# A change to a kernel

A Trainium2 kernel in raw Bass. Each change is traced through the code before it is run; then its result is given, and at the end why.

## The inputs

From the reference program:

~~~python
D_MODEL = 1024
BATCH = 1
SEQ = 2048
DEPTH = 1
DEC_BATCH = 8
DEC_SEQ = 8
PAST_LEN = 16384
PAGE_SIZE = 128
N_META = 16
HEAD_DIM = 64
ATT_HEADS = D_MODEL // HEAD_DIM
KV_HEADS = ATT_HEADS // 4
GQA_GROUP = ATT_HEADS // KV_HEADS
ATT_WIDTH = ATT_HEADS * HEAD_DIM
KV_WIDTH = KV_HEADS * HEAD_DIM
WINDOW = 128
ATT_SCALE = HEAD_DIM ** -0.5
ML_HEADS = 4
ML_WIDTH = D_MODEL
ML_DHEAD = ML_WIDTH // ML_HEADS
CHUNK = 128
ROPE_THETA = 10000.0
RMS_EPS = 1e-6
IN_WIDTHS = (ATT_WIDTH, KV_WIDTH, KV_WIDTH, ATT_WIDTH, ML_WIDTH, ML_WIDTH, ML_WIDTH, ML_WIDTH, ML_WIDTH, ML_HEADS, ML_HEADS, D_MODEL, D_MODEL)
N_IN = sum(IN_WIDTHS)
F_GATE_OFF = sum(IN_WIDTHS[:10])
kernel_name = "hybrid_swa_sink_mlstm_gated_merge_step"
_drawn_inputs = setup_inputs
def setup_inputs(seed: int = 0) -> dict:
    key = jax.random.key(seed)
    ks = jax.random.split(key, 20)
    f32 = jnp.float32
    x_prompt = jax.random.normal(ks[0], (BATCH, SEQ, D_MODEL), f32)
    x_sample = jax.random.normal(ks[1], (DEC_BATCH, DEC_SEQ, D_MODEL), f32)
    cache_win_k = jax.random.normal(ks[2], (DEPTH, DEC_BATCH, WINDOW, KV_HEADS, HEAD_DIM), f32)
    cache_win_v = jax.random.normal(ks[3], (DEPTH, DEC_BATCH, WINDOW, KV_HEADS, HEAD_DIM), f32)
    cache_meta_k = jax.random.normal(ks[4], (DEPTH, DEC_BATCH, N_META, KV_HEADS, HEAD_DIM), f32)
    cache_meta_v = jax.random.normal(ks[5], (DEPTH, DEC_BATCH, N_META, KV_HEADS, HEAD_DIM), f32)
    state_C = 0.05 * jax.random.normal(ks[6], (DEPTH, DEC_BATCH, ML_HEADS, ML_DHEAD, ML_DHEAD), f32)
    state_n = 0.1 * jnp.abs(jax.random.normal(ks[7], (DEPTH, DEC_BATCH, ML_HEADS, ML_DHEAD), f32))
    state_m = jax.random.normal(ks[8], (DEPTH, DEC_BATCH, ML_HEADS), f32)
    meta_tokens = jax.random.normal(ks[9], (N_META, D_MODEL), f32)
    g_pre = 1.0 + 0.05 * jax.random.normal(ks[10], (DEPTH, D_MODEL), f32)
    w_in = jax.random.normal(ks[11], (DEPTH, D_MODEL, N_IN), f32) * (D_MODEL ** -0.5)
    b_in = 0.02 * jax.random.normal(ks[12], (DEPTH, N_IN), f32)
    b_in = b_in.at[:, F_GATE_OFF:F_GATE_OFF + ML_HEADS].add(jnp.linspace(3.0, 6.0, ML_HEADS, dtype=f32))
    sinks = 0.5 * jax.random.normal(ks[13], (DEPTH, ATT_HEADS), f32)
    w_pa = jax.random.normal(ks[14], (DEPTH, ATT_WIDTH, D_MODEL), f32) * (ATT_WIDTH ** -0.5)
    w_pb = jax.random.normal(ks[15], (DEPTH, ML_WIDTH, D_MODEL), f32) * (ML_WIDTH ** -0.5)
    w_out = jax.random.normal(ks[16], (DEPTH, D_MODEL, D_MODEL), f32) * (D_MODEL ** -0.5)
    g_post = 1.0 + 0.05 * jax.random.normal(ks[17], (DEPTH, D_MODEL), f32)
    return {"x_prompt": x_prompt, "x_sample": x_sample,
            "cache_win_k": cache_win_k, "cache_win_v": cache_win_v,
            "cache_meta_k": cache_meta_k, "cache_meta_v": cache_meta_v,
            "state_C": state_C, "state_n": state_n, "state_m": state_m,
            "meta_tokens": meta_tokens, "g_pre": g_pre, "w_in": w_in, "b_in": b_in, "sinks": sinks,
            "w_pa": w_pa, "w_pb": w_pb, "w_out": w_out, "g_post": g_post}
def setup_inputs(seed=0):
    import zlib
    import numpy as np
    out = dict(_drawn_inputs(seed))
    spreads = {}
    factors = {'sinks': 8.0}
    for name, (base, spread) in spreads.items():
        noise = np.random.default_rng([zlib.crc32(name.encode()), seed]).standard_normal(out[name].shape)
        drawn = base * np.exp(spread * noise) if base else spread * noise
        out[name] = __import__('jax').numpy.asarray(drawn.astype(out[name].dtype))
    for name, factor in factors.items():
        out[name] = (out[name] * factor).astype(out[name].dtype)
    return out
~~~

## The kernel

This version passes the check below. Parts that the changes do not touch are left out, as marked.

~~~python
from contextlib import ExitStack
import numpy as np
import concourse.bass as bass
from concourse import mybir
F32 = mybir.dt.float32
F32R = mybir.dt.float32r
ACT = mybir.ActivationFunctionType
ALU = mybir.AluOpType
AX_X = mybir.AxisListType.X
P = 128
D = 1024
KT = D // P
# ... lines 13 to 28 left out
NT = NPT + 1
# ... lines 30 to 48 left out
LW = 512
KH = KT // 2
N_PASS = 10
ZM, H0, H1, H2, H3, GA, PA, GB, PB, OUT = range(N_PASS)
# ... lines 53 to 55 left out
NEEDED = (T3, B22, B11, B21, T2, T1, T4)
# ... lines 57 to 59 left out
N_UNIT = 4 * len(NEEDED)
# ... lines 61 to 83 left out
def pass_weight(inputs, s):
    plain = {PA: "w_pa", PB: "w_pb", OUT: "w_out"}
# ... lines 86 to 150 left out
def laid_out(inputs):
# ... lines 152 to 167 left out
    blocks = [pass_weight(inputs, p).reshape(2, KH, P, 2, LW).transpose(0, 3, 2, 1, 4).reshape(4, P, KH * LW)
# ... lines 169 to 177 left out
def split_hi(nc, k, c, col):
    nc.scalar.activation(k.w_hi[:, :, col:col + P], staged(k, c), ACT.Copy).then_inc(k.w_hi_ready, 1)
# ... lines 180 to 245 left out
def unit_source(k, v):
    s, block, kt = v // N_UNIT, NEEDED[v % N_UNIT // KH], v % KH
    src = k.l_blocks[s, RAW_OF[block]] if block in RAW_OF else k.difs_t[s, DIF_OF[block]]
    return src[:, kt * LW:(kt + 1) * LW]
EARLY_ORDER = [KH * block + kt for block in (2, 3, 0, 1, 4) for kt in range(KH)]
def weight_row(k, at, part, kt):
    if at < 2:
        return k.w_early[:, at, part, kt, :]
    if at < 6:
        return k.w_all[:, at % 2, KH * part + kt, (at // 2 - 1) * LW:(at // 2) * LW]
    return k.w_all[:, :, KH * part + kt, 2 * LW:W_COLS]
def staged_unit(k, v):
    return k.w_plain[:, :, v % KH, 2 * LW:W_COLS]
def unit_part(k, at, part, kt, n):
    row = weight_row(k, at, part, kt)
    return row if at == 6 else row.rearrange("p (t n) -> p t n", n=n)
def attention(nc, k):
    QC, KC, VC, ZC = 0, GRP * HD, GRP * HD + HD, GRP * HD + 2 * HD
    NK = NMETA + 3 * HD
    META, LOW, LATE = HD, HD + NMETA, 2 * HD + NMETA
    W = GRP * HD
    with ExitStack() as ctx:
# ... lines 268 to 296 left out
        kt = sb("kt", [P, 2, 2, NK])
# ... lines 298 to 378 left out
        def chunk_splits(a, t):
            if a == 0:
                own = {13: (0, 1), 14: (2, 3), 15: (4,)}.get(t, ())
# ... lines 382 to 391 left out
        def early_place(e):
            if e >= EARLY - KH:
                return k.w_plain[:, 1, e % KH, LW:2 * LW].rearrange("p (t n) -> p t n", n=P)
            return k.w_plain[:, e % 2, KH * (e // 2 % 2):KH * (e // 2 % 2 + 1), LW:LW + P]
# ... lines 396 to 413 left out
        def _(sp):
# ... lines 415 to 574 left out
            for q in range(4, 6):
                sp.wait_ge(k.prod, q - 3)
# ... lines 577 to 585 left out
        def _(pool):
# ... lines 587 to 590 left out
            nc.gpsimd.memset(kt[:, :, :, :], 0.0).then_inc(setup, 1)
# ... lines 592 to 687 left out
        def _(act):
# ... lines 689 to 699 left out
            def split_made(r, projected):
# ... lines 701 to 704 left out
                nc.scalar.activation(k.h_hi[:, r % 2], k.h_raw[:, r % 2], ACT.Copy).then_inc(k.h_hi_ready, 1)
# ... lines 706 to 713 left out
            nc.scalar.activation(k.w_hi[:, :, gate_cols], S["wif"][:], ACT.Copy).then_inc(gate_hi, 1)
# ... lines 715 to 723 left out
            def slot(a, t, m, u, half):
# ... lines 725 to 728 left out
                nc.scalar.activation(qt[:, :, :], p_t[:, 0:2 * P].rearrange("p (j c) -> p j c", c=P),
                                     ACT.Copy).then_inc(qt_ready, 1)
# ... lines 731 to 733 left out
                if i > NPT // 2 and x == 1:
                    act.wait_ge(pair_step, 8 * (i - 1) + 2)
                    nc.scalar.activation(k.h_raw[:, 1, 0:KH], k.h_raw[:, 1, 0:KH], ACT.Copy, scale=-1.0).then_inc(negated, 1)
                    act.wait_ge(negated, 1)
                if i and (x == 1 or x == 2 and i <= NPT // 2):
# ... lines 739 to 743 left out
                    nc.scalar.activation(sum_hi[row][:, :, :], k.h_raw[:, row], ACT.Copy).then_inc(pair_hi_ready[row], 1)
# ... lines 745 to 760 left out
                for g in range(GRP):
# ... lines 762 to 764 left out
                    nc.scalar.activation(pt[:, g, :], pbank(g)[:, 0:2 * P], ACT.Copy).then_inc(pt_ready, 1)
# ... lines 766 to 781 left out
                nc.scalar.activation(gt[:, :], gate_bank(), ACT.Copy, scale=0.5).then_inc(gt_ready, 1)
                for c in own:
                    act_split(c, a, t, m)
                for e in early_units(m):
# ... lines 786 to 793 left out
                    nc.scalar.activation(early_part(e, 0), early_place(e), ACT.Copy).then_inc(k.upper_done, 1)
# ... lines 795 to 805 left out
            def scan_step(t):
# ... lines 807 to 811 left out
                elif t == 10:
# ... lines 813 to 815 left out
                    nc.scalar.activation(rows[:, 0, :], p_o[0:MH * NT, 256:256 + P], ACT.Copy).then_inc(rows_ready, 1)
                elif t == 13:
                    act.wait_ge(scan_pe, 7)
                    nc.scalar.activation(rows[:, 1, :], p_o[0:MH * NT, 256:256 + P], ACT.Copy).then_inc(rows_ready, 1)
            def sample_softmax(a):
# ... lines 821 to 828 left out
                nc.scalar.activation(spt[:, 0, :], p_p[0][:, 0:3 * P], ACT.Copy).then_inc(smp_act, 1)
                act.wait_ge(smp_pe, n0 + 5)
                nc.scalar.activation(spt[:, 1, :], p_p[1][:, 0:3 * P], ACT.Copy).then_inc(smp_act, 1)
            all_steps(KVH, slot)
        @block.vector
        def _(dve):
# ... lines 835 to 918 left out
            def slot(a, t, m, u, half):
# ... lines 920 to 929 left out
                if tile0:
                    V.tensor_copy(kt[:, :, :, META:LOW].rearrange("p a b n -> p (a b) n"),
# ... lines 932 to 935 left out
                V.tensor_copy(kt[:, u, :, LOW:LATE], k_low.unsqueeze(1).to_broadcast([P, 2, HD]))
                V.tensor_copy(kt[:, u, 1, 0:HD], k_high).then_inc(kt_ready, 1)
# ... lines 938 to 1002 left out
            def next_keys(u):
                V.tensor_copy(kt[:, 1 - u, :, LATE:NK], p_t[:, 2 * P + HD:3 * P].unsqueeze(1).to_broadcast([P, 2, HD]))
                V.tensor_copy(kt[:, 1 - u, 0, 0:HD], p_t[:, 2 * P:2 * P + HD]).then_inc(kn_ready, 1)
# ... lines 1006 to 1099 left out
            dve.wait_ge(k.prod, 2)
# ... lines 1101 to 1105 left out
        def _(pe):
# ... lines 1107 to 1291 left out
            def scores(m, u, groups):
                for g in groups:
                    r = (g % 2) * HD
                    for e in range(2):
                        q = T.matmul(pbank(g)[e * HD:(e + 1) * HD, 0:NK], qt[r:r + HD, g // 2, e * HD:(e + 1) * HD],
                                     kt[r:r + HD, u, e, :], start=True, stop=True)
# ... lines 1298 to 1344 left out
            def first_products(qs):
                for q in qs:
# ... lines 1347 to 1353 left out
                    last.then_inc(k.prod, 1)
# ... lines 1355 to 1357 left out
N_ITEM = 1 + NPT // 2
N_SINGLE, N_PAIR = 4, 7
N_PROD = N_SINGLE + N_PAIR * (N_ITEM - 1)
Q_ALL = N_PASS * N_PROD
# ... lines 1362 to 1364 left out
P1, P6, P5, P7, P2, P3, P4 = range(7)
PAIR_BLOCK = (B11, T2, T1, T3, B21, B22, T4)
STORING = (ZM, GA, PA, GB)
SCALING = (PA, PB, OUT)
SUMMED = (PA, PB, OUT)
# ... lines 1370 to 1374 left out
TAIL = N_UNIT * PA
DIF_LEAD = 2
DIF_PLACES = [N_PROD * H0 + 6 + 3 * i for i in range(14)]
for _s, _n in ((H1, 16), (H2, 15), (H3, 15)):
    DIF_PLACES += [N_PROD * _s + 8 + i * 14 // 5 for i in range(_n)]
DIF_PLACES += [N_PROD * GA + 14 + 8 * i for i in range(4)]
DIF_AT = {c: DIF_PLACES[c - DIF_FIRST] for c in range(DIF_FIRST, N_DIF)}
DIF_NOW = {q: c for c, q in DIF_AT.items()}
def place(q):
    s, j = q // N_PROD, q % N_PROD
# ... lines 1385 to 1387 left out
def first_product(g):
    s, i = g // N_ITEM, g % N_ITEM
    return N_PROD * s + (N_SINGLE + N_PAIR * (i - 1) if i else 0)
# ... lines 1391 to 1397 left out
def split_count(q):
    return N_PROD * SUMMED.index(q // N_PROD) + q % N_PROD
# ... lines 1400 to 1403 left out
    if j in (P5, P6, P7, P3):
        return k.sh_t[i - 1, :, {P5: 1, P6: 2, P7: 0, P3: 3}[j]]
    return k.hh_t[2 * i if j == P4 else 2 * i - 1, :, 0 if j == P1 else 1]
def load_operand(eng, k, q):
    eng.dma_start(k.a_all[:, :, q % NA].bitcast(F32).rearrange("p s j n -> p s (j n)"), operand_source(k, q)).then_inc(k.op_in[q % NA], 16)
def operand_landed(q):
    return 16 * (N_PROD // NA * STREAMED.index(q // N_PROD) + q % N_PROD // NA + 1)
def pairs_before(g):
    return g - (g + N_ITEM - 1) // N_ITEM
def sums_before(g):
    i = g % N_ITEM
    return (1 + 4 * (N_ITEM - 1)) * SUMMED.index(g // N_ITEM) + (1 + 4 * (i - 1) if i else 0)
def tile_rows(g):
    i = g % N_ITEM
    return (2 * i - 1, 2 * i) if i else (0,)
def line_of(g, row):
    return 2 if is_single(g) else (0, 1 + 2 * (pairs_before(g) % 2))[row]
def row_turn(passes, g, row):
    return (N_ITEM - row) * passes.index(g // N_ITEM) + g % N_ITEM + 1 - row
def stored_count(g, row):
    n, i = STORING.index(g // N_ITEM), g % N_ITEM
    if is_single(g):
        return 16 * (n + 1)
    return 16 * ((N_ITEM - 1) * n + i) if row == 0 else 16 * ((N_ITEM - 1) // 2 * n + (i + 1) // 2)
def former_item(g, row):
    if row:
        p = pairs_before(g) - 2
        return N_ITEM * (p // (N_ITEM - 1)) + p % (N_ITEM - 1) + 1 if p >= 0 else None
    h = g - N_ITEM if is_single(g) else (g - 2 if is_single(g - 1) else g - 1)
    return h if h >= 0 else None
def turn_before(t):
    return 0 if t == 1 else (t - 2 if t > 2 else None)
def tile_number(g, row):
    return NT * (g // N_ITEM - H0) + tile_rows(g)[row]
def item_of(n):
    h, t = n // NT, n % NT
    return N_ITEM * (H0 + h) + (t + 1) // 2, (1 - t % 2 if t else 0)
def turned_at(n):
    h, t = n // NT, n % NT
    b = N_PROD * (H0 + h)
    if t < 6:
        return b + (7, 14, 17, 20, 22, 25)[t]
    return b + N_SINGLE + N_PAIR * (t // 2) + (5 if t % 2 else 2)
def scored_at(n):
    return turned_at(n) + 1
def mixed_at(n):
# ... lines 1450 to 1455 stand in the diff
SAMPLE = {mixed_at(NT * h): h for h in range(MH)}
UPDATE = {mixed_at(NT * h) + 1 + x: (h, x) for h in range(MH) for x in range(4)}
def updates_by(n):
    return n - n // NT
def lower_by_dve(v):
# ... lines 1461 to 1467 stand in the diff
def unit_split_at(v):
# ... lines 1469 to 1475 stand in the diff
    return (v - TAIL) % (2 * NW) if v >= TAIL else (v - RING) % NW
def former_unit(v):
    before = v - 2 * NW if v - 2 * NW >= TAIL else v - NW
    if v >= TAIL and v - 2 * NW < TAIL:
        before = v - NW if v < TAIL + NW else None
    return before if before is not None and before >= RING else None
def unit_landed(v):
    turns = 0
    while v is not None:
        turns, v = turns + 1, former_unit(v)
    return 16 * turns
def unit_free(v):
    s, x = v // N_UNIT, v % N_UNIT // KH
    return N_PROD * s - 6 + x if s else 0
def unit_loaded_at(v):
    s, x = v // N_UNIT, v % N_UNIT
    if s == 0:
        return -4 if x < RING + NW else unit_split_at(v) - 1
    if s >= PA:
        return N_PROD * (s - 1) + 40 + x if x < 2 * NW else unit_split_at(v) - 2
    return N_PROD * (s - 1) + 46 + x if x < NW else unit_split_at(v) - 1
SPLITS_AT, LOWERS_AT, LOADS_AT = {}, {}, {}
for _v in range(EARLY, N_UNITS):
    SPLITS_AT.setdefault(unit_split_at(_v), []).append(_v)
    LOWERS_AT.setdefault(unit_lowered_at(_v), []).append(_v)
    if _v >= RING:
        LOADS_AT.setdefault(unit_loaded_at(_v), []).append(_v)
def stream(nc, k):
    with ExitStack() as ctx:
        def sb(name, shape, dt=F32):
            return ctx.enter_context(nc.sbuf_tensor("st_" + name, shape, dt))
        def sem(name):
            return k.sem("st_" + name)
        sums = k.h_raw[:, :, :, :].rearrange("p u (s j) n -> p (u s) j n", j=KH)
        t1, t2, u2, u3 = (sb(name, [P, LW]) for name in ("t1", "t2", "u2", "u3"))
        bias = sb("bias", [P, D])
        first = k.h_raw[:, 1].rearrange("p j n -> p (j n)")
        c = sb("c", [P, 4, D + 1])
        waiting = sb("waiting", [P, NW, LW])
        small = sb("small", [P, 8])
        eps, ss, sd, rstd = small[:, 0:1], small[:, 1:3], small[:, 3:5], small[:, 5:7]
        mt = bias[:, :].rearrange("p (j n) -> p j n", n=P)
        with ExitStack() as under:
            def mb(name, shape):
                return under.enter_context(nc.sbuf_tensor("mx_" + name, shape, F32))
            z = mb("z", [P, 2, MD])
# ... lines 1522 to 1541 left out
        more_waiting = sb("more_waiting", [P, NW, LW])
        gpost, junk = e[:, 2], e[:, 3]
        bank_x, bank_y, bank_z = k.bank_first, k.bank_second, k.bank_third
# ... lines 1545 to 1547 left out
        op_in, prod = k.op_in, k.prod
# ... lines 1549 to 1555 left out
        c11_ready, c12_ready, c21_ready, c22_ready = sem("c11"), k.c12_ready, sem("c21"), sem("c22")
# ... lines 1557 to 1598 left out
        def wait_qk(eng, n):
# ... lines 1600 to 1602 left out
            else:
                eng.wait_ge(c11_ready, g + 1)
# ... lines 1605 to 1618 left out
        def operand(q):
# ... lines 1620 to 1623 left out
            return {P1: raw_block(g, 0, 0), P5: sums[:, 0], P6: sums[:, 1], P7: sums[:, 2], P3: sums[:, 3], P2: raw_block(g, 0, 1),
# ... lines 1625 to 1629 left out
        def negated(q):
            return q % N_PROD == 0
        def sums_taken(g, which):
# ... lines 1633 to 1635 left out
            if h // N_ITEM not in SUMMED:
                return N_PROD * SUMMED.index(g // N_ITEM)
            return split_count(first_product(h) + (1 if is_single(h) else (P5, P6, P7, P3)[which])) + 1
        def wait_line(eng, g, row, part):
            h = former_item(g, row)
            if h is None:
                return
            s, at = h // N_ITEM, line_of(h, row)
            if s in STORING:
                eng.wait_ge(c_out[at], stored_count(h, row))
            elif s in HEAD_PASSES:
                n = tile_number(h, row)
                if part == 0:
                    eng.wait_ge(qk_tr, n + 1)
                    eng.wait_ge(kw_ready, n + 1)
                else:
                    eng.wait_ge(tanh_ready, n + 1)
                    if n % NT:
                        eng.wait_ge(u_done, updates_by(n))
                    else:
                        eng.wait_ge(us_done, JD * NB * (n // NT + 1))
            elif s == PB:
                eng.wait_ge(mt_tr, tile_rows(h)[row] + 1)
            else:
                eng.wait_ge(scaled[row], row_turn(SCALING, h, row))
        def wait_whole(eng, g, row):
# ... lines 1662 to 1664 left out
            else:
                eng.wait_ge(c11_ready, g + 1)
# ... lines 1667 to 1673 left out
        def unit_view(v):
# ... lines 1675 to 1677 left out
            return (waiting[:, at] if at < NW else more_waiting[:, at - NW]).rearrange("p (i n) -> p i n", n=LW // 2 if slot_of(v) == 6 else P)
# ... lines 1679 to 1688 left out
        def _(sp):
            def next_operand(q):
                if q // N_PROD in STREAMED:
                    sp.wait_ge(prod, q - NA + 1)
                    load_operand(sp, k, q)
            def load_unit(v):
                s, block, kt = v // N_UNIT, NEEDED[v % N_UNIT // KH], v % KH
                if 2 * KH * s >= DIF_FIRST and block not in RAW_OF:
                    for out in dif_out:
                        sp.wait_ge(out, 16 * (KH * s + kt - DIF_FIRST // 2 + 1))
                if former_unit(v) is not None:
                    wait_unit(sp, former_unit(v))
                at = waiting_slot(v)
                if v == TAIL + NW:
                    sp.wait_ge(state_out, 16 * (MH + 2))
                    sp.wait_ge(cs_out, 16 * NB * MH)
                    for i in range(2):
                        sp.wait_ge(y_out[i], 16 * N_TILES // 2)
                sp.dma_start(waiting[:, at] if at < NW else more_waiting[:, at - NW], unit_source(k, v)).then_inc(unit_in[at], 16)
# ... lines 1708 to 1718 left out
            def load_z(n):
                h, t = n // NT, n % NT
                if n >= 2:
                    sp.wait_ge(gate_ready, n - 1)
                if h == 0:
                    row = 0 if t == 0 else 1 - t % 2
                    sp.wait_ge(c_out[line_of((t + 1) // 2, row)], stored_count((t + 1) // 2, row))
                sp.dma_start(z[:, n % 2], k.zm_t[t, :, h * MD:(h + 1) * MD]).then_inc(z_in[n % 2], 16)
            def store_y(n):
                sp.wait_ge(yt_ready, n + 1)
                j = KT + JD * (n // NT)
                sp.dma_start(k.y_t[n % NT, :, j:j + JD, :], yt[:, n % 2]).then_inc(y_out[n % 2], 16)
            def load_e(g, row):
                s, t, n = g // N_ITEM, tile_rows(g)[row], row_turn(SCALING, g, row)
                if s == OUT and g % N_ITEM > row:
                    sp.wait_ge(out_done[row], 16 * (g % N_ITEM - row))
                elif n > 1:
                    sp.wait_ge(scaled[row], n - 1)
                if s == OUT:
                    if t == 0:
                        sp.dma_start(e[S0:P, 0], k.x_sample.rearrange("b t d -> (b t) d")).then_inc(e_in[0], 16)
                    else:
                        sp.dma_start(e[:, row], k.x_prompt[0, (t - 1) * P:t * P]).then_inc(e_in[row], 16)
                else:
                    sp.wait_ge(c_out[line_of(g, row)], stored_count(g - N_ITEM, row))
                    sp.dma_start(e[:, row], (k.ga_t if s == PA else k.gb_t)[t]).then_inc(e_in[row], 16)
            def store(g, row):
                s, t, at = g // N_ITEM, tile_rows(g)[row], line_of(g, row)
                if s == ZM:
                    wait_whole(sp, g, row)
                    sp.dma_start(k.zm_t[t], c[:, at, 0:D] if g else first).then_inc(c_out[at], 16)
                elif s in GATING:
                    sp.wait_ge(tanh_done[row], row_turn(GATING, g, row))
                    sp.dma_start((k.ga_t if s == GA else k.gb_t)[t], c[:, at, 0:D]).then_inc(c_out[at], 16)
                else:
                    sp.wait_ge(scaled[row], row_turn(SCALING, g, row))
                    if s == PA:
                        sp.dma_start(k.pa_t[t], c[:, at, 0:D]).then_inc(c_out[at], 16)
                    elif t == 0:
                        sp.dma_start(k.o_y_s.rearrange("b t d -> (b t) d"), e[S0:P, row]).then_inc(out_done[row], 16)
                    else:
                        sp.dma_start(k.o_y_p[0, (t - 1) * P:t * P], e[:, row]).then_inc(out_done[row], 16)
            def mixers_of(q):
                for n in (0, 1) if q == 40 else ():
                    load_rows(n)
                if q == 44:
# ... lines 1765 to 1771 stand in the diff
                        load_rows(n)
                n = SCORE.get(q - 2)
                if n:
                    store_y(n - 1)
                if q - 3 == mixed_at(N_TILES - 1) + 2:
                    store_y(N_TILES - 1)
                s, x = q // N_PROD, q % N_PROD
                if s in HEAD_PASSES:
                    h = s - H0
                    if x in (13, 14, 15, 16):
                        i = x - 13
                        sp.wait_ge(cs_ready, JD * NB * h + 4 * i + 4)
                        for b in (i, i + NB // 2):
                            sp.dma_start(k.o_s_c[0, b, h].rearrange("(j p) e -> p j e", p=P), cs[:, b, :, 0:MD]).then_inc(cs_out, 16)
                    if x == 32 and h + 1 < MH:
                        sp.wait_ge(nout_ready, 2 * h + 1)
                        sp.wait_ge(cs_out, 16 * NB * (h + 1))
                        load_states(h + 1)
                    if h == 0 and x == 24:
                        for dst, src in ((k.o_s_wk, k.cache_win_k), (k.o_s_wv, k.cache_win_v)):
                            sp.dma_start(dst[0, :, 0:WIN - DT].rearrange("b w h d -> b (w h d)"),
                                         src[0, :, DT:WIN].rearrange("b w h d -> b (w h d)")).then_inc(shift_out, 16)
                if s - 1 in HEAD_PASSES and x == 9:
                    h = s - 1 - H0
                    sp.wait_ge(c_ready, NT * (h + 1))
                    sp.dma_start(k.o_p_c[0, 0, h].rearrange("(j p) e -> p j e", p=P),
                                 cn[:, h % 2, :, 0:MD]).then_inc(state_out, 16)
                if s == GA and x == 14:
                    sp.wait_ge(n_row, 1)
# ... lines 1801 to 1810 stand in the diff
                if x == N_PROD - 3 and s + 1 in STREAMED and s in STREAMED or q == N_PROD * PA + 12:
                    new = s + 1
                    sp.wait_ge(c11_ready, N_ITEM * (new if s in STREAMED else s))
                    load_bias(new)
                g = begun(q + 6)
                if g is not None and g // N_ITEM in (PA, PB) and g % N_ITEM == 0:
                    if g // N_ITEM == PA:
                        sp.wait_ge(state_out, 16 * (MH + 2))
                        sp.wait_ge(cs_out, 16 * NB * MH)
                        for i in range(2):
                            sp.wait_ge(y_out[i], 16 * N_TILES // 2)
                    load_e(g, 0)
                g = begun(q)
                if g is not None and (g // N_ITEM in (PA, PB) and g % N_ITEM or g == N_ITEM * OUT):
                    load_e(g, 0)
                g = ended(q - 1, 0)
                if g is not None and g // N_ITEM in STORING:
                    store(g, 0)
                mixers_of(q)
                g = ended(q - 2, 1)
                if g is not None and g // N_ITEM in STORING:
                    store(g, 1)
                g = begun(q - 2)
                if g is not None and not is_single(g) and g // N_ITEM in (PA, PB):
                    load_e(g, 1)
                if q == N_PROD * OUT + 3:
                    sp.wait_ge(merged[0], N_ITEM)
                    sp.dma_start(gpost, k.g_post.to_broadcast([P, D])).then_inc(gpost_in, 16)
                g = ended(q - 3, 0)
                if g is not None and g // N_ITEM == OUT:
                    store(g, 0)
                g = begun(q - 5)
                if g is not None and g > N_ITEM * OUT:
                    load_e(g, 0)
                g = ended(q - 5, 1)
                if g is not None and g // N_ITEM == OUT:
                    store(g, 1)
                g = begun(q - 7)
                if g is not None and g > N_ITEM * OUT:
                    load_e(g, 1)
            sp.wait_ge(out_done[0], 16 * N_ITEM)
            sp.wait_ge(out_done[1], 16 * (N_ITEM - 1))
            sp.wait_ge(c_out[2], 16 * len(STORING))
            sp.wait_ge(c_out[0], 16 * len(STORING) * (N_ITEM - 1))
            for i in (1, 3):
                sp.wait_ge(c_out[i], 16 * len(STORING) * (N_ITEM - 1) // 2)
            sp.wait_ge(shift_out, 32)
            sp.wait_ge(k.at_kv_out, 16 * KVH * (2 * NB + 4))
        @block.gpsimd
        def _(pool):
# ... lines 1861 to 1892 left out
            for q in range(Q_ALL + 8):
# ... lines 1894 to 1897 left out
                if q == N_PROD * PB:
                    for row in range(2):
                        load_pa(N_ITEM * PB + row, 0 if row == 0 else 1)
                for v in LOWERS_AT.get(q, ()):
# ... lines 1902 to 1906 left out
        def _(act):
            A = nc.scalar
            def split_operand(q):
# ... lines 1910 to 1917 left out
                if q >= NA:
                    act.wait_ge(prod, q - NA + 1)
                A.activation(k.a_all[:, 0, q % NA], operand(q), ACT.Copy, scale=-1.0 if negated(q) else 1.0).then_inc(a_hi, 1)
            def load_dif(c):
# ... lines 1922 to 1925 left out
                else:
                    act.wait_ge(c11_ready, N_ITEM)
# ... lines 1928 to 1933 left out
            def upper_unit(v):
# ... lines 1935 to 1940 left out
                if unit_free(v):
                    act.wait_ge(prod, unit_free(v))
                A.activation(unit_half(v, 0), unit_view(v), ACT.Copy).then_inc(k.upper_done, 1)
            def gate(g, row):
                wait_whole(act, g, row)
                at = line_of(g, row)
                A.activation(c[:, at, 0:D], c[:, at, 0:D], ACT.Tanh, scale=0.5).then_inc(tanh_done[row], 1)
            def mean_square(g, row):
# ... lines 1949 to 1957 left out
                A.activation(junk, c[:, line_of(g, row), 0:D], ACT.Square, accum_out=ss[:, row:row + 1]).then_inc(ss_ready, 1)
# ... lines 1959 to 1961 left out
                A.activation(sd[:, row:row + 1], ss[:, row:row + 1], ACT.Sqrt, bias=eps, scale=1.0 / D).then_inc(sd_ready, 1)
            def evict_mt(g, row):
                n = tile_rows(g)[row]
                act.wait_ge(mt_tr, n + 1)
                if n == 0:
                    act.wait_ge(c11_ready, N_ITEM * PB)
                    act.wait_ge(c12_ready, N_ITEM * PB)
                for j in range(2):
                    if n:
                        act.wait_ge(mt_out[j], 16 * n)
                    A.activation(mt[:, j * KH:(j + 1) * KH, :], bank_t[j][:, :].rearrange("p (j n) -> p j n", n=P),
                                 ACT.Copy, scale=0.5).then_inc(mt_ready, 1)
# ... lines 1974 to 1976 left out
            def load_raw(g):
                x, s, t, n = summed_number(g), g // N_ITEM, tile_rows(g)[0], len(tile_rows(g))
                if g == N_ITEM * PA:
                    act.wait_ge(state_out, 16 * (MH + 2))
                    act.wait_ge(cs_out, 16 * NB * MH)
                    for i in range(2):
                        act.wait_ge(y_out[i], 16 * N_TILES // 2)
# ... lines 1984 to 1986 left out
                if s == OUT:
                    for i in range(2):
                        act.wait_ge(mt_out[i], 16 * (t + n))
                src = {PA: k.y_t[t:t + n, :, 0:KT], PB: k.y_t[t:t + n, :, KT:2 * KT], OUT: k.m_t[t:t + n]}[s]
                act.dma_start(raw[:, x % 2, 0:n], src.rearrange("a p j n -> p a j n")).then_inc(raw_in[x % 2], 16)
            def mixer_first(q):
                n = SCORE.get(q - 1)
                if n is not None:
                    act.wait_ge(wlog_ready, n + 1)
                    A.activation(wexp[:, :], wexp[:, :], ACT.Exp).then_inc(wexp_ready, 1)
                n = TURN.get(q - 1)
                if n is None:
                    return
                h, t = n // NT, n % NT
                act.wait_ge(qk_tr, n + 1)
                if n:
                    act.wait_ge(s_done, n)
                    act.wait_ge(qat_ready, n)
                A.activation(qkt[:, :, :], p_t[:, :].rearrange("p (j c) -> p j c", c=P), ACT.Copy).then_inc(qkt_ready, 1)
                if n:
                    act.wait_ge(u_done, updates_by(n - 1))
                    if n % NT == 1:
                        act.wait_ge(kwz_ready, NB // 2 * (h + 1))
                        act.wait_ge(um_done, h + 1)
                wait_qk(act, n)
                A.activation(kw[:, :], c[:, line(n), MD:2 * MD], ACT.Copy, scale=k.wl_col[:, h, t:t + 1]).then_inc(kw_ready, 1)
                if t == 0:
                    act.wait_ge(const_in[1], 16)
                    act.wait_ge(kw_ready, n + 1)
                    if h:
                        act.wait_ge(us_done, JD * NB * h)
                    for b in range(NB // 2):
                        A.activation(kwz[:, b, :], kw[:, :], ACT.Copy, scale=seqpair[:, b:b + 1]).then_inc(kwz_ready, 1)
            def mixer_second(q):
                n = TURN.get(q - 1)
                if n is not None:
                    wait_ov(act, n)
                    act.wait_ge(z_in[n % 2], 16 * (n // 2 + 1))
                    if n:
                        act.wait_ge(y_ready, n)
                    A.activation(to[:, :], c[:, line(n), 2 * MD:3 * MD], ACT.Tanh, scale=0.5)
                    A.activation(tz[:, :], z[:, n % 2], ACT.Tanh, scale=0.5).then_inc(tanh_ready, 1)
                n = SCORE.get(q - 1)
                if n:
                    transposed_y(n - 1)
                if q - 1 == mixed_at(N_TILES - 1) + 2:
                    transposed_y(N_TILES - 1)
            def transposed_y(n):
                act.wait_ge(y_tr, n + 1)
                if n >= 2:
                    act.wait_ge(y_out[n % 2], 16 * (n // 2))
                A.activation(yt[:, n % 2], p_s[:, 0:2 * P].rearrange("p (j c) -> p j c", c=P), ACT.Copy, scale=0.25).then_inc(yt_ready, 1)
            for v in SPLITS_AT[-3]:
                upper_unit(v)
            for q in range(-3, Q_ALL + 8):
                if 0 < q <= Q_ALL:
                    s, i, j = place(q - 1)
                    m = pairs_before(N_ITEM * s + i)
                    if i and j == P1 and s not in STREAMED:
# ... lines 2046 to 2055 stand in the diff
                    store_dif(DIF_NOW[q - DIF_LEAD])
                mixer_first(q)
                if q + 3 < Q_ALL:
                    split_operand(q + 3)
                mixer_second(q)
                for row in range(2):
                    g = ended(q - row, row)
                    if g is not None and g // N_ITEM in GATING:
                        gate(g, row)
                    g = ended(q - 2 * row, row)
                    if g is not None and g // N_ITEM == OUT:
                        mean_square(g, row)
                    g = ended(q - 3 - 3 * row, row)
                    if g is not None and g // N_ITEM == PB:
                        evict_mt(g, row)
                if q >= 0:
                    for v in SPLITS_AT.get(q, ()):
                        upper_unit(v)
                for ahead in (7, 9):
                    g = begun(q + ahead)
                    if g is not None and g // N_ITEM in SUMMED and ahead == (7 if g % N_ITEM == 1 else 9):
                        load_raw(g)
        @block.vector
        def _(dve):
            V = nc.vector
            V.memset(c[:, :, D:D + 1], 1.0).then_inc(ones_set, 1)
            def split_operand(q):
                if q // N_PROD in STREAMED:
                    return
                dve.wait_ge(a_hi, split_count(q) + 1)
                hi = k.a_all[:, 0, q % NA].bitcast(F32)
                if negated(q):
                    V.scalar_tensor_tensor(out=k.a_all[:, 1, q % NA], in0=operand(q), scalar=-1.0, in1=hi,
                                           op0=ALU.mult, op1=ALU.subtract).then_inc(a_lo, 1)
                else:
                    V.tensor_tensor(k.a_all[:, 1, q % NA], operand(q), hi, ALU.subtract).then_inc(a_lo, 1)
            def lower_unit(v):
                dve.wait_ge(k.upper_done, v + 1)
                V.tensor_tensor(unit_half(v, 1), unit_view(v), unit_half(v, 0).bitcast(F32),
                                ALU.subtract).then_inc(lower_done_dve, 1)
            def scale_row(g, row, cols):
                dve.wait_ge(e_in[row], 16 * row_turn(SCALING, g, row))
                V.scalar_tensor_tensor(out=c[:, line_of(g, row), cols], in0=e[:, row, cols], scalar=1.0, in1=c[:, line_of(g, row), cols],
                                       op0=ALU.add, op1=ALU.mult).then_inc(scaled[row], 1)
            def merge_row(g, row):
                at, n = line_of(g, row), row_turn((PB,), g, row)
                dve.wait_ge(scaled[row], row_turn(SCALING, g, row))
# ... lines 2103 to 2109 left out
            def bias_of(s):
                return k.h_raw[:, 0].rearrange("p j n -> p (j n)") if s == ZM else bias[:, :]
            def evict_single(g, j):
                s = g // N_ITEM
                bank, ready = (bank_z, c11_ready) if j == 3 else (bank_x, c12_ready)
                cols = slice(0, LW) if j == 3 else slice(LW, D)
                if g == 0 and j == 1:
                    return
                wait_line(dve, g, 0, 0 if j == 3 else 1)
                if s in STREAMED:
                    wait_bias(s)
                    V.tensor_tensor(c[:, 2, cols] if g else first[:, cols], bank[:, :], bias_of(s)[:, cols], ALU.add).then_inc(ready, 1)
                elif s == OUT:
                    V.tensor_copy(c[:, 2, cols], bank[:, :]).then_inc(ready, 1)
                else:
                    dve.wait_ge(e_in[0], 16 * row_turn(SCALING, g, 0))
                    V.scalar_tensor_tensor(out=c[:, 2, cols], in0=e[:, 0, cols], scalar=1.0, in1=bank[:, :],
                                           op0=ALU.add, op1=ALU.mult).then_inc(ready, 1)
                    if j == 3:
                        dve.wait_ge(c11_ready, g + 1)
                        dve.wait_ge(c12_ready, g + 1)
                        dve.sem_inc(scaled[0], 1)
                        if s == PB:
                            merge_row(g, 0)
            def evict_pair(g, j):
                s, m = g // N_ITEM, pairs_before(g)
                if j == P1 and s in STREAMED:
                    dve.wait_ge(c21_ready, m)
                    dve.wait_ge(u3_ready, m)
                    wait_bias(s)
                    V.tensor_tensor(t2[:, :], bank_x[:, :], bias_of(s)[:, LW:D], ALU.add).then_inc(t2_ready, 1)
                    V.tensor_tensor(t1[:, :], bank_x[:, :], bias_of(s)[:, 0:LW], ALU.add).then_inc(t1_ready, 1)
                elif j == P6:
                    if s in STREAMED:
                        dve.wait_ge(t2_ready, STREAMED.index(s) * (N_ITEM - 1) + g % N_ITEM)
                    else:
                        dve.wait_ge(t1_ready, m + 1)
                    dve.wait_ge(c12_ready, g)
                    V.tensor_tensor(u2[:, :], bank_y[:, :], t2[:, :] if s in STREAMED else t1[:, :], ALU.add).then_inc(u2_ready, 1)
                elif j == P7:
                    dve.wait_ge(c22_ready, m)
                    V.tensor_tensor(u3[:, :], bank_y[:, :], t2[:, :] if s in STREAMED else t1[:, :], ALU.add).then_inc(u3_ready, 1)
                    wait_line(dve, g, 1, 1)
                    dve.wait_ge(u3_ready, m + 1)
                    V.tensor_tensor(c[:, line_of(g, 1), LW:D], bank_z[:, :], u3[:, :], ALU.add).then_inc(c22_ready, 1)
                elif j == P2:
# ... lines 2156 to 2162 stand in the diff
                elif j == P3:
                    wait_line(dve, g, 0, 1)
                    dve.wait_ge(u2_ready, m + 1)
                    V.tensor_tensor(c[:, 0, LW:D], bank_z[:, :], u2[:, :], ALU.add).then_inc(c12_ready, 1)
                    if s in (PA, PB):
                        dve.wait_ge(c11_ready, g + 1)
                        dve.wait_ge(c12_ready, g + 1)
                        scale_row(g, 0, slice(LW, D))
                        if s == PB:
                            merge_row(g, 0)
                elif j == P4:
                    wait_line(dve, g, 1, 0)
                    dve.wait_ge(t1_ready, m + 1)
                    V.tensor_tensor(c[:, line_of(g, 1), 0:LW], bank_y[:, :], t1[:, :], ALU.add).then_inc(c21_ready, 1)
            def make_sums(g, which):
                n = sums_before(g)
                if g == N_ITEM * PA and which == 0:
                    for out in dif_out:
                        dve.wait_ge(out, 16 * ((N_DIF - DIF_FIRST) // 2))
                if which == 0 or is_single(g):
                    wait_raw(dve, g)
                if is_single(g):
                    if which == 0:
                        dve.wait_ge(a_lo, sums_taken(g, 0))
                        V.tensor_tensor(sums[:, 0], raw_block(g, 0, 0), raw_block(g, 0, 1), ALU.add).then_inc(sums_ready, 1)
                elif which == 0:
                    dve.wait_ge(a_lo, sums_taken(g, 0))
                    V.tensor_tensor(sums[:, 0], raw_block(g, 1, 0), raw_block(g, 1, 1), ALU.add).then_inc(sums_ready, 1)
                    dve.wait_ge(sums_ready, n + 1)
                    dve.wait_ge(a_lo, sums_taken(g, 1))
                    V.tensor_tensor(sums[:, 1], sums[:, 0], raw_block(g, 0, 0), ALU.subtract).then_inc(sums_ready, 1)
                else:
                    dve.wait_ge(a_lo, sums_taken(g, 2))
                    V.tensor_tensor(sums[:, 2], raw_block(g, 0, 0), raw_block(g, 1, 0), ALU.subtract).then_inc(sums_ready, 1)
                    dve.wait_ge(sums_ready, n + 2)
                    dve.wait_ge(a_lo, sums_taken(g, 3))
                    V.tensor_tensor(sums[:, 3], raw_block(g, 0, 1), sums[:, 1], ALU.subtract).then_inc(sums_ready, 1)
            def norm_row(g, row):
                n, at = tile_rows(g)[row] + 1, line_of(g, row)
                dve.wait_ge(sd_ready, n)
                if turn_before(n - 1) is not None:
                    dve.wait_ge(normed, turn_before(n - 1) + 1)
                if n == 1:
                    dve.wait_ge(gpost_in, 16)
                V.reciprocal(rstd[:, row:row + 1], sd[:, row:row + 1]).then_inc(rstd_ready, 1)
                dve.wait_ge(rstd_ready, n)
# ... lines 2209 to 2292 left out
            for q in range(-3, Q_ALL + 8):
                if 0 < q <= Q_ALL:
                    s, i, j = place(q - 1)
                    g = N_ITEM * s + i
                    if i or j in (1, 3):
                        dve.wait_ge(prod, q)
# ... lines 2299 to 2302 left out
                h = META.get(q - 1)
                if h is not None:
                    meta(h)
                n = MIX.get(q - 1)
                if n is not None:
                    outputs(n)
                n = SCORE.get(q - 1)
# ... lines 2310 to 2321 left out
                n = TURN.get(q - 1)
                if n is not None:
                    queries(n)
                n = SCORE.get(q - 1)
# ... lines 2326 to 2329 left out
                if q == N_PROD * GA + 13:
# ... lines 2331 to 2333 left out
                if g is not None and g // N_ITEM in (PA, PB):
# ... lines 2335 to 2338 left out
                for row in range(2):
                    g = ended(q - 2 - 3 * row, row)
                    if g is not None and g // N_ITEM == OUT:
                        norm_row(g, row)
                for v in LOWERS_AT.get(q if q != 4 else -3, ()) if q >= 0 else ():
# ... lines 2344 to 2346 left out
        def _(pe):
# ... lines 2348 to 2359 left out
            def product(q):
# ... lines 2361 to 2369 left out
                if not i:
                    bank, fresh = bank_x if j < 2 else bank_z, j in (0, 2)
                    if j == 0:
                        pe.wait_ge(c11_ready, g)
                    if j == 2:
                        pe.wait_ge(c12_ready, g)
                else:
                    bank = {P1: bank_x, P2: bank_x, P5: bank_z, P3: bank_z, P6: bank_y, P7: bank_y, P4: bank_y}[j]
                    fresh = j in (P1, P5, P6)
                    if j == P1:
                        pe.wait_ge(c12_ready if is_single(g - 1) else c11_ready, g)
                    elif j == P5:
                        pe.wait_ge(c11_ready if is_single(g - 1) else c12_ready, g)
                    elif j == P6:
                        pe.wait_ge(c21_ready, m)
                    elif j == P2:
# ... lines 2386 to 2406 left out
                last.then_inc(prod, 1)
# ... lines 2408 to 2487 left out
            for q in range(N_SINGLE, Q_ALL):
# ... lines 2489 to 2493 left out
                if q in TURN:
                    turn(TURN[q])
# ... lines 2496 to 2499 left out
                if q == mixed_at(N_TILES - 1) + 2:
                    y_transposed(N_TILES - 1)
                if q == N_PROD * GA + 11:
                    pe.wait_ge(qkt_ready, N_TILES)
# ... lines 2504 to 2511 left out
def hybrid_layer(nc, k):
    with ExitStack() as ctx:
# ... lines 2514 to 2527 left out
        k.difs_t = nc.dram_tensor("difs_t", [N_PASS, 4, P, KH * LW], F32).ap()
# ... lines 2529 to 2538 left out
        k.op_in, k.prod, k.h_projected = [sem(f"op_in{i}") for i in range(NA)], sem("prod"), sem("h_projected")
        k.bank_first, k.bank_second, k.bank_third = (ctx.enter_context(nc.psum_tensor(f"bank_{name}", [P, 512], F32))
# ... lines 2541 to 2550 left out
        k.w_early = sb("w_early", [P, 2, 2, KH, LW], F32R)
# ... lines 2552 to 2555 left out
        k.spare = sb("spare", [P, LW])
# ... lines 2557 to 2641 left out
~~~

## The check

Each version is built for the chip and then run in the instruction-level simulator with its race detector on. The run must end, and the outputs must be finite and agree with the reference within bounds. A version can fail by a data race, a semaphore race, a deadlock, NaN or inf, wrong values, a read of memory that it has not written, or a refusal by the build. The simulator fills memory that was never written with NaN and refuses most reads of bytes that still belong to an earlier tile.

## Change 1, to the kernel above

~~~diff
--- before.py
+++ after.py
@@ -1450,6 +1450,7 @@
     return turned_at(n) + 2
 N_TILES = MH * NT
 TURN = {turned_at(n): n for n in range(N_TILES)}
+NEEDS_ROWS = {turned_at(n) - (4 if n % NT >= 6 else 2): n for n in range(N_TILES)}
 SCORE = {scored_at(n): n for n in range(N_TILES)}
 MIX = {mixed_at(n): n for n in range(N_TILES)}
 META = {scored_at(NT * h) + 1: h for h in range(MH)}
@@ -1461,7 +1462,7 @@
     s, kt = v // N_UNIT, v % KH
     if s == 0:
         return v >= EARLY and kt % 2 == 1
-    return kt != 3 if s < PA else True
+    return True
 def lower_counts(v):
     by_dve = sum(lower_by_dve(x) for x in range(v))
     return v - by_dve, by_dve
@@ -1469,7 +1470,7 @@
     s, x = v // N_UNIT, v % N_UNIT
     if s == 0:
         return -3 if x < EARLY + KH else 5 + (x - EARLY - KH) // 2
-    return N_PROD * s - 6 + (x * 2 // 5 if s == OUT else x // 3 if s >= PA else x // 2)
+    return N_PROD * s - 6 + (x // 3 if s >= PA else x // 2)
 def unit_lowered_at(v):
     return unit_split_at(v) + (1 if v >= TAIL else 0)
 def waiting_slot(v):
@@ -1765,7 +1766,7 @@
                     sp.dma_start(lmask[:, :, :], k.c_lmask).then_inc(const_in[0], 16)
                     sp.dma_start(seqpair[:, :], k.c_seqpair).then_inc(const_in[1], 16)
                     load_states(0)
-                n = TURN.get(q + 2)
+                n = NEEDS_ROWS.get(q)
                 if n is not None:
                     load_z(n)
                     if n >= 2:
@@ -1801,10 +1802,14 @@
                     sp.dma_start(k.o_s_n[0].rearrange("b h d -> (b h) d"), nrow[0:NB * MH, :]).then_inc(state_out, 16)
                     sp.dma_start(k.o_p_n[0, 0], nrow[NB * MH:, :]).then_inc(state_out, 16)
             for q in range(-4, Q_ALL + 8):
+                for v in LOADS_AT.get(q, ()):
+                    if v < TAIL:
+                        load_unit(v)
                 if 6 <= q + LOADED_AHEAD < Q_ALL:
                     next_operand(q + LOADED_AHEAD)
                 for v in LOADS_AT.get(q, ()):
-                    load_unit(v)
+                    if v >= TAIL:
+                        load_unit(v)
                 if q < 0:
                     continue
                 s, x = q // N_PROD, q % N_PROD
@@ -2046,10 +2051,6 @@
                         act.wait_ge(prod, q)
                         act.wait_ge(c21_ready, m)
                         A.activation(t1[:, :], bank_x[:, :], ACT.Copy).then_inc(t1_ready, 1)
-                    if i and j == P2 and s == OUT:
-                        act.wait_ge(prod, q)
-                        wait_line(act, N_ITEM * s + i, 0, 0)
-                        A.activation(c[:, 0, 0:LW], bank_x[:, :], ACT.Copy).then_inc(c11_ready, 1)
                 if q + DIF_LEAD in DIF_NOW:
                     load_dif(DIF_NOW[q + DIF_LEAD])
                 if q - DIF_LEAD in DIF_NOW:
@@ -2156,7 +2157,9 @@
                     wait_line(dve, g, 0, 0)
                     if s in STREAMED:
                         V.tensor_tensor(c[:, 0, 0:LW], bank_x[:, :], bias_of(s)[:, 0:LW], ALU.add).then_inc(c11_ready, 1)
-                    elif s != OUT:
+                    elif s == OUT:
+                        V.tensor_copy(c[:, 0, 0:LW], bank_x[:, :]).then_inc(c11_ready, 1)
+                    else:
                         dve.wait_ge(e_in[0], 16 * row_turn(SCALING, g, 0))
                         V.scalar_tensor_tensor(out=c[:, 0, 0:LW], in0=e[:, 0, 0:LW], scalar=1.0, in1=bank_x[:, :],
                                                op0=ALU.add, op1=ALU.mult).then_inc(c11_ready, 1)
~~~

### Trace

1. The hunks in order.
 - Hunk 1 adds the dict `NEEDS_ROWS`, keyed by `turned_at(n) - (4 if n % NT >= 6 else 2)` for `n in range(N_TILES)`.
 - Hunk 2 makes `lower_by_dve` return True for every unit of passes s >= 1. This touches the Pool/DVE split of lower halves and their two counters.
 - Hunk 3 gives OUT units the split position `N_PROD * s - 6 + x // 3`, in place of `x * 2 // 5`.
 - Hunk 4 makes `mixers_of` choose `n` from `NEEDS_ROWS.get(q)` instead of `TURN.get(q + 2)`. This touches `z`, `z_in`, `gate_ready` and the `load_rows` transfers.
 - Hunk 5 issues `load_unit(v)` for v < TAIL ahead of `next_operand` on SP, and v >= TAIL after it.
 - Hunk 6 removes the ACT copy of `bank_x` to `c[:, 0, 0:LW]` for OUT, which increments `c11_ready`.
 - Hunk 7 adds that copy on DVE in the P2 branch.

2. Constants. SEQ 2048 with 128-row tiles gives NPT = 16, so NT = 17 and N_ITEM = 9. N_PROD = 4 + 7·8 = 60 and Q_ALL = 600. KH = 4, N_UNIT = 28, MH = 4, N_TILES = 68. ZM is pass 0, H0..H3 are 1..4, GA 5, PA 6, GB 7, PB 8, OUT 9. TAIL = 168.

3. Hunk 1, keys by hand. `turned_at` returns `b + (7, 14, 17, 20, 22, 25)[t]` for t < 6. Otherwise it returns `b + N_SINGLE + N_PAIR * (t // 2) + (5 if t % 2 else 2)`. Offsets from b for t = 0..16 are 7, 14, 17, 20, 22, 25, 27, 30, 34, 37, 41, 44, 48, 51, 55, 58, 62. The new keys subtract 2 for t < 6 and 4 from t = 6 on: 5, 12, 15, 18, 20, 23, 23, 26, 30, 33, 37, 40, 44, 47, 51, 54, 58. The next head starts at 65, so heads do not overlap. Are all keys distinct? They are not: t = 5 gives 25 - 2 = 23 and t = 6 gives 27 - 4 = 23. For h = 0 both are q = 83. The comprehension visits n = 5 and then n = 6, so `NEEDS_ROWS[83] = 6` and tile 5 has no key. The same happens to n = 22, 39 and 56. `TURN` itself is unaffected, because its keys 25 and 27 differ.

4. Hunk 4, effect on loads. `n = NEEDS_ROWS.get(q)` followed by `load_z(n)` is the call that issues z loads inside `mixers_of`, and the `q == 40` lines call only `load_rows(n)` for 0 and 1. Could tile 5's z come from elsewhere? The SP lines at the end of `mixers_of` store y, states and window rows, and none of the printed ones calls `load_z`. Therefore z loads for n = 5, 22, 39 and 56 are never issued. Rows for those tiles go missing too, since the `load_rows(n)` under `n >= 2` has the same n.

5. The consumer. ACT, in `mixer_second`, iterates `TURN`, which still holds n = 5 at q = 85, and executes `act.wait_ge(z_in[n % 2], 16 * (n // 2 + 1))`. For n = 5 that is `z_in[1]` >= 48. Increments on `z_in[1]` are 16 for n = 1 and 16 for n = 3, making 32. The next odd load is n = 7, at q = 86 on SP. Could that load lift the count to 48 and let tile 5 continue with wrong data? `load_z(7)` first runs `sp.wait_ge(gate_ready, n - 1)`, that is gate_ready >= 6. The lines that increment `gate_ready` are left out. If the gate of a tile follows its `tanh_ready`, as the name and the reuse of `z[:, n % 2]` require, the sixth gate needs tile 5's tanh, which is the instruction waiting. SP and ACT then wait on each other.

6. A count that does not need the unseen lines. Odd n in 0..67 number 34, and two of them (5 and 39) are lost, so `z_in[1]` can reach at most 16·32 = 512. Tile 67 waits for 16·(33 + 1) = 544. Likewise the even ones lose 22 and 56, so `z_in[0]` ends at 512 and tile 66 waits for 544. Even if tile 5 slipped past, ACT stops for ever at the latest near the end of H3. Reaching 544 would take 34 transfers of 16 each, and 32 exist. The hang is therefore reached on any schedule that gets that far. A DMA adds exactly its stated 16, as the Trainium skill's DMA page on completion semaphores says, so no partial count closes the gap.

7. Other keys. For t >= 6 loads move two places earlier. At t = 6 `load_z(6)` waits `gate_ready` >= 5, the gates of tiles 0..4, and tile 4 turns at offset 22, so SP can be released. The z slot 6 % 2 = 0 was last read by tile 4, covered by that wait. No further fault is found here.

8. Hunk 2. `lower_counts` sums `lower_by_dve(x)`, so the expected counts follow the new rule. The Pool `LOWERS_AT` loop has lines left out, and the DVE loop's body too; whether they filter by `lower_by_dve` is not visible. For s >= PA the result is unchanged. DVE's `lower_unit` waits `k.upper_done` >= v + 1 before reading the upper half, which orders kt == 3 units as it ordered the others.

9. Hunk 3. OUT units with x = 4 now split at 540 - 6 + 1 = 535, and `unit_free` is 534 + 1 = 535, so `wait_ge(prod, 535)` is not early. For x = 27 the split is at 543, against 544 before. The slots from x // 3 equal those PA and PB use. This lies well after H0.

10. Hunk 5. For v < TAIL the load now precedes `next_operand(q + LOADED_AHEAD)`. Does the weight load wait on something needing that operand? The load waits on `wait_unit` of a former unit, whose split place is earlier than this load, and operands up to one less are already issued. The value of LOADED_AHEAD is left out; nothing printed shows a cycle.

11. Hunks 6 and 7. The OUT item's `c11_ready` is now incremented on DVE after `wait_line(dve, g, 0, 0)`, and DVE has `dve.wait_ge(prod, q)` for `i or j in (1, 3)`. An fp32 `tensor_copy` from `bank_x` to SBUF is legal. The removed ACT waits belonged to that copy alone. One increment replaces one increment, so PE's `c11_ready` waits keep their counts.

12. Weighing. The collision at key b + 23 is certain, and it leaves tile 5 of head 0 without its z and row transfers. ACT is expected to stop at q = 86 waiting for `z_in[1]` >= 48, with SP blocked on `gate_ready` >= 6. The count of 32 loads against 34 makes the stop unavoidable later in any case. No printed line yields an earlier race or bad value. The forecast is a deadlock.

Verdict before the run: it deadlocks (chance of passing: 2 in 100).

### Result

The version deadlocked.

~~~text
DeadlockException: Deadlock detected!
simulate(): machine quiescent with 17 timeline(s) still parked — deadlock:
  core 0 I-16310: parked on SemWait { wait: SyncWait { sync_type: semaphore, id: 200, ant_name: Some("st_gate_ready"), wait_mode: sem_ge_imm, wait_value: Some(6), wait_reg: None }, receive_overhead_ns: 0 }
  core 0 I-18765: parked on SemWait { wait: SyncWait { sync_type: semaphore, id: 126, ant_name: Some("st_dif_in0"), wait_mode: sem_ge_imm, wait_value: Some(80), wait_reg: None }, receive_overhead_ns: 35 }
  core 0 I-19488: parked on SemWait { wait: SyncWait { sync_type: semaphore, id: 184, ant_name: Some("st_z_in1"), wait_mode: sem_ge_imm, wait_value: Some(48), wait_reg: None }, receive_overhead_ns: 4 }
[cut]
~~~

## Trying a fix

Steps 3 to 5 found it. `st_gate_ready` >= 6 is `load_z(7)` on SP; `st_z_in1` >= 48 is ACT's wait for tile 5, whose key 83 went to tile 6. The `st_dif_in0` wait is likely downstream; the list is cut. The repair supplies one distinct key per tile.

~~~diff
--- before.py
+++ after.py
@@ -1451,5 +1451,5 @@
 N_TILES = MH * NT
 TURN = {turned_at(n): n for n in range(N_TILES)}
-NEEDS_ROWS = {turned_at(n) - (4 if n % NT >= 6 else 2): n for n in range(N_TILES)}
+NEEDS_ROWS = {turned_at(n) - (4 if n % NT >= 8 else 2): n for n in range(N_TILES)}
 SCORE = {scored_at(n): n for n in range(N_TILES)}
 MIX = {mixed_at(n): n for n in range(N_TILES)}
~~~

The offsets become 5, 12, 15, 18, 20, 23, 25, 28, 30, 33 and so on: all distinct, so 68 loads are issued. Each key stays at least three places behind the turn of tile n - 2, as before the change; threshold 7 would leave tile 7 only one. Left-out waits in `load_rows`, the Pool lower loop and `mean_square` could still hide a fault in another hunk, but the printed counts balance, so a pass is likely. Chance of passing: 83 in 100.

The patched version passed the check.

The run bears out that the lost keys made the deadlock; the patched version was not run on a chip. The patch also moves tile 7, which shared its key with no other tile, so the run does not show whether its first key, b + 26, would have been safe. The patch cures the fault. It gives up part of the earlier loading: tiles 6 and 7 of each head load two places before their turn, where the change meant four. Hunks 2, 3 and 5 to 7 passed only together, so none is proven alone. The origin of the `st_dif_in0` wait was guessed from left-out lines.

## Why change 1 failed

The deciding rule comes from the code: a dict comprehension keeps one value per key, and the last tile visited wins. Before the change SP read `TURN.get(q + 2)`, which takes the same offset off every tile, so the distinct places of `TURN` stayed distinct. A chip would hang too: the missing transfers are absent from the program.

The trace in hindsight. The forecast was right. Step 3 decided it by finding both keys at b + 23, and steps 4 to 6 carried it to the waits that the message prints. Step 5 rested on a guess about who increments `gate_ready`, which the parked wait supports; step 6 made the hang independent of that guess. Step 10 rested on the unprinted `LOADED_AHEAD` and `NW`, and left out the waits on `dif_out` that `load_unit` makes for some units; step 8 rested on unprinted loop bodies. The patched version keeps hunks 2 to 7 unchanged and passes, so the run met no fault from them together in the simulator.

To carry over. When a schedule is a dict keyed by a computed place and the offset changes at some index, list the keys on both sides of that index and check that the dict still holds one entry per tile.
